# A change to a kernel

A Trainium2 kernel in Tile. Each change is traced through the code before it is run; then its result is given, and at the end why.

## The reference

~~~python
import numpy as np
def setup_inputs():
    num_nodes, num_edges, dim = 4096, 65536, 128
    src = np.random.randint(0, num_nodes, size=num_edges)
    dst = np.random.randint(0, num_nodes, size=num_edges)
    return {
        "node_features": np.random.randn(num_nodes, dim).astype(np.float32),
        "edge_index_src": src.astype(np.int32),
        "edge_index_dst": dst.astype(np.int32),
    }
def reference(node_features: np.ndarray, edge_index_src: np.ndarray,
              edge_index_dst: np.ndarray) -> np.ndarray:
    num_nodes, dim = node_features.shape
    output = np.zeros((num_nodes, dim), dtype=np.float32)
    for i in range(len(edge_index_src)):
        output[edge_index_dst[i]] += node_features[edge_index_src[i]]
    return output
import numpy as _np_drawn
_drawn = setup_inputs
def setup_inputs():
    _np_drawn.random.seed(219964988)
    return _drawn()
~~~

## The kernel

This version passes the check below.

~~~python
from contextlib import ExitStack
import concourse.bass as bass
import concourse.tile as tile
from concourse import bass_utils, mybir
from concourse._compat import with_exitstack
from concourse.masks import make_identity, make_lower_triangular
P = 128
F32 = mybir.dt.float32
BF16 = mybir.dt.bfloat16
I32 = mybir.dt.int32
U16 = mybir.dt.uint16
OP = mybir.AluOpType
AX = mybir.AxisListType
NB = 32
NCH = 24
NJ = 22
NH = NCH // 2
NQ = NCH // 4
QH = NQ // 2
CODE0 = 0x2000
ROW0 = P + (CODE0 >> 7)
KG = 8
GROUPS = (4, 8, 8, 4)
GE = 2
GB = 6
@with_exitstack
def kernel_body(
    ctx: ExitStack,
    tc: tile.TileContext,
    node_features: bass.AP,
    edge_index_src: bass.AP,
    edge_index_dst: bass.AP,
    out: bass.AP,
):
    nc = tc.nc
    N, D = node_features.shape
    E = edge_index_src.shape[0]
    T = E // P
    src32 = edge_index_src.tensor.reshape([E]).bitcast(I32)
    dst32 = edge_index_dst.tensor.reshape([E]).bitcast(I32)
    cst = ctx.enter_context(tc.tile_pool(name="cst", bufs=1))
    flagp = ctx.enter_context(tc.tile_pool(name="flagp", bufs=1))
    dram = ctx.enter_context(tc.tile_pool(name="dram", bufs=1, space=bass.MemoryType.DRAM))
    fmax = flagp.tile([P, 8], F32, name="fmax")
    flag_i = flagp.tile([1, 1], I32, name="flag_i")
    x3d = dram.tile([ROW0 + N, 3 * P], BF16, name="x3d")
    ident = cst.tile([P, P], F32, name="ident")
    make_identity(nc, ident[:])
    with ExitStack() as fast:
        fast.enter_context(tc.manual_schedule())
        _fast(fast, tc, node_features, src32, dst32, out, ident, fmax, flag_i, x3d, T)
    over = nc.values_load(flag_i[0:1, 0:1], min_val=0, max_val=1)
    with tc.If(over > 0):
        _general(tc, node_features, edge_index_src, edge_index_dst, out, ident)
def _fast(ctx, tc, X, src32, dst32, out, ident, fmax, flag_i, x3d, T):
    nc = tc.nc
    V, S, G, PE = nc.vector, nc.scalar, nc.gpsimd, nc.tensor
    COPY = mybir.ActivationFunctionType.Copy
    sb1 = ctx.enter_context(tc.tile_pool(name="sb1", bufs=1))
    sb2 = ctx.enter_context(tc.tile_pool(name="sb2", bufs=2))
    xg = ctx.enter_context(tc.tile_pool(name="xg", bufs=GB))
    ps = ctx.enter_context(tc.tile_pool(name="ps", bufs=2, space=bass.MemoryType.PSUM))
    NT = NCH * NJ
    raw = sb1.tile([P, 7 * NT], I32, name="raw", tag="c1")
    rawd = raw[:, :2 * NT].rearrange("p (t w) -> p t w", w=2)
    raws = raw[:, 2 * NT:4 * NT].rearrange("p (t w) -> p t w", w=2)
    blk_i = raw[:, 4 * NT:5 * NT]
    code_i = raw[:, 5 * NT:6 * NT]
    sblk_i = raw[:, 6 * NT:]
    nc.sync.dma_start(out=rawd[:, :T, :], in_=bass.AP(dst32, 0, [[2 * T, P], [2, T], [1, 2]]))
    nc.scalar.dma_start(out=raws[:, :T, :], in_=bass.AP(src32, 0, [[2 * T, P], [2, T], [1, 2]]))
    V.memset(rawd[:, T:, :], 4096)
    V.memset(raws[:, T:, :], 0)
    NX = 4
    BX = NB // NX
    xf = []
    for i in range(NX):
        xf.append(xg.tile([P, BX, P], F32, name="xf", tag="xg"))
        nc.sync.dma_start(out=xf[i][:], in_=X[i * BX * P:(i + 1) * BX * P, :].rearrange(
            "(s p) f -> p s f", p=P))
    identb = sb1.tile([P, P], BF16, name="identb")
    before = sb1.tile([P, P], BF16, name="before")
    ones = sb1.tile([P, P], BF16, name="ones")
    upto = sb1.tile([P, P], BF16, name="upto")
    iota = sb1.tile([P, P], U16, name="iota")
    iotas = sb1.tile([P, P], U16, name="iotas")
    zrow = sb1.tile([P, 3 * P], BF16, name="zrow")
    V.tensor_copy(out=identb[:], in_=ident[:])
    G.memset(ones[:], 1.0)
    G.affine_select(out=before[:], in_=ones[:], pattern=[[1, P]], base=0,
                    channel_multiplier=-1, compare_op=OP.is_gt, fill=0.0)
    G.affine_select(out=upto[:], in_=ones[:], pattern=[[-1, P]], base=0,
                    channel_multiplier=1, compare_op=OP.is_ge, fill=0.0)
    G.iota(iota[:], pattern=[[1, P]], base=0, channel_multiplier=0)
    G.iota(iotas[:], pattern=[[1, P]], base=CODE0 >> 7, channel_multiplier=0)
    psi = ps.tile([P, 2, P // 2], I32, name="psi", tag="psi", bufs=1)
    V.tensor_copy(out=psi[:, 0], in_=iota[:].bitcast(I32))
    V.tensor_copy(out=psi[:, 1], in_=iotas[:].bitcast(I32))
    piota, piotas = psi[:, 0].bitcast(U16), psi[:, 1].bitcast(U16)
    G.memset(zrow[:], 0.0)
    nc.sync.dma_start(out=x3d[:P, :], in_=zrow[:])
    nc.sync.dma_start(out=x3d[P:ROW0, :], in_=zrow[:ROW0 - P, :])
    p2b = [sb1.tile([P, NCH, P], BF16, name=f"p2b{i}") for i in range(2)]
    for t in p2b:
        G.memset(t[:, :NH, 64:], 0.0)
        G.memset(t[:, NH:, :64], 0.0)
    d_lo = rawd[:, :, 0]
    s_lo = raws[:, :, 0]
    kdh = [sb1.tile([P, NJ, NH], BF16, name=f"kd{h}") for h in range(2)]
    kb = sb1.tile([P, NQ, NJ, 4], BF16, name="kb")
    ka = sb1.tile([P, NQ, NJ, 4], U16, name="ka")
    V.tensor_single_scalar(out=blk_i, in_=d_lo, scalar=7, op=OP.logical_shift_right)
    for h in range(2):
        V.tensor_copy(out=kdh[h][:], in_=blk_i.rearrange("p (j c) -> p j c", c=NCH)[
            :, :, h * NH:(h + 1) * NH])
    oh1 = [sb1.tile([P, NJ, QH, NB, 4], BF16, name=f"oh1{h}", tag=f"o{h}") for h in range(2)]
    def oh1s(h):
        for b in range(NB):
            V.tensor_single_scalar(
                out=oh1[h][:].rearrange("p j q b l -> p (j q) b l")[:, :, b, :],
                in_=kdh[h][:].rearrange("p j (q l) -> p (j q) l", l=4),
                scalar=float(b), op=OP.is_equal)
    oh1s(0)
    V.tensor_scalar(out=code_i, in0=s_lo, scalar1=127, scalar2=7,
                    op0=OP.bitwise_and, op1=OP.logical_shift_left)
    V.scalar_tensor_tensor(out=code_i, in0=d_lo, scalar=127, in1=code_i,
                           op0=OP.bitwise_and, op1=OP.bitwise_or)
    V.tensor_single_scalar(out=sblk_i, in_=s_lo, scalar=7, op=OP.logical_shift_right)
    oh1s(1)
    def by_quad(t):
        return t.rearrange("p (j q l) -> p q j l", q=NQ, l=4)
    x3 = sb1.tile([P, NB, 3, P], BF16, name="x3")
    def x_part(i, v):
        part = x3[:, i * BX:(i + 1) * BX, v, :]
        S.activation(out=part, in_=xf[i][:], func=COPY, scale=-1.0)
        if v < 2:
            G.dma_start(out=xf[i][:], in_=part, accum_op=OP.add)
        else:
            at = ROW0 + i * BX * P
            nc.sync.dma_start(
                out=x3d[at:at + BX * P, :].rearrange("(s p) w -> p s w", p=P),
                in_=x3[:, i * BX:(i + 1) * BX, :, :].rearrange("p s v f -> p s (v f)"))
    for i in range(NX):
        x_part(i, 0)
    S.activation(out=kb[:], in_=by_quad(sblk_i), func=COPY, bias=1.0)
    S.activation(out=ka[:], in_=by_quad(code_i), func=COPY, bias=float(CODE0))
    kab = ka[:].bitcast(BF16)
    cum1 = [sb1.tile([P, NJ, QH, NB, 4], BF16, name=f"cum1{h}", tag=f"c{h}") for h in range(2)]
    def flat(t):
        return t[:].rearrange("p j q b l -> p j (q b l)")
    psb1 = ps.tile([P, 512], F32, name="psb1", tag="psA", bufs=3)
    for j in range(NJ):
        PE.matmul(out=psb1[:, :384], lhsT=before[:], rhs=flat(oh1[0])[:, j],
                  start=j == 0, stop=j == NJ - 1)
    S.copy(out=flat(cum1[0])[:, 0], in_=psb1[:, :384])
    def counts():
        c, o = flat(cum1[1]), flat(oh1[1])
        for j in range(NJ):
            psc = ps.tile([P, 512], F32, name="psc", tag="psA", bufs=3)
            todo = [(before, o[:, j])]
            if j >= 1:
                todo.append((ones, o[:, j - 1]))
            if j >= 2:
                todo += [(upto, o[:, j - 2]), (identb, c[:, j - 2])]
            for i, (w, rhs) in enumerate(todo):
                PE.matmul(out=psc[:, :384], lhsT=w[:], rhs=rhs, start=i == 0,
                          stop=i == len(todo) - 1)
            S.copy(out=c[:, j], in_=psc[:, :384])
            yield
    counting = counts()
    v1 = {}
    def spread1(q):
        v1[q] = sb2.tile([P, NJ, 2, NB, 4], BF16, name="v1", tag="t1")
        for k, key in ((0, kab), (1, kb[:])):
            V.tensor_tensor(out=v1[q][:, :, k], in0=oh1[q // QH][:, :, q % QH],
                            in1=key[:, q, :, None, :].to_broadcast([P, NJ, NB, 4]), op=OP.mult)
            yield
    rank1 = [sb1.tile([P, QH, 4, NJ, 2], BF16, name=f"rank1{h}") for h in range(2)]
    HJ = NJ // 2
    def ranks(h):
        for i in range(2):
            js = slice(i * HJ, (i + 1) * HJ)
            V.tensor_tensor(out=cum1[h][:, js], in0=cum1[h][:, js], in1=oh1[h][:, js], op=OP.mult)
            psr = ps.tile([P, 512], F32, name="psr", tag="psA", bufs=3)
            for b in range(NB):
                PE.matmul(out=psr[:, :HJ * NH], lhsT=identb[:],
                          rhs=cum1[h][:, js, :, b, :].rearrange("p j q l -> p (j q) l"),
                          start=b == 0, stop=b == NB - 1)
            for k in range(2):
                S.copy(out=rank1[h][:, :, :, js, k],
                       in_=psr[:, :HJ * NH].rearrange("p (j q l) -> p q l j", q=QH, l=4))
    def place(q):
        at = (q % 2 * QH + q // 2) * 4
        return slice(at, at + 4)
    sa = sb1.tile([P, NCH, NB], BF16, name="sa")
    sbk = sb1.tile([P, NCH, NB], BF16, name="sbk")
    def onehot(dst, keys2, n, m=P, io=None):
        io = (piota if io is None else io)[:, None, :m].to_broadcast([P, n, m])
        V.tensor_tensor(
            out=dst.rearrange("p i (m k) -> p i m k", k=2),
            in0=io.rearrange("p i (m k) -> p i m k", k=2),
            in1=keys2[:, :, None, :].to_broadcast([P, n, m // 2, 2]), op=OP.is_equal)
    def move1(q, meanwhile=lambda: None):
        psm = ps.tile([P, 512], F32, name="psm", tag="misc", bufs=1)
        for l in range(4):
            if l % 2 == 0:
                p1 = sb2.tile([P, 2, NJ, P], BF16, name="p1", tag="t2")
            onehot(p1[:, l % 2], rank1[q // QH][:, q % QH, l], NJ)
            js = [j for j in range(NJ) if j * NCH + q * 4 + l < T]
            for j in js:
                PE.matmul(out=psm[:, l * 64:(l + 1) * 64], lhsT=p1[:, l % 2, j, :],
                          rhs=v1[q][:, j, :, :, l].rearrange("p k b -> p (k b)"),
                          start=j == js[0], stop=j == js[-1])
            if l == 1:
                meanwhile()
        pv = psm[:, :256].rearrange("p (l k b) -> p l k b", l=4, k=2)
        S.copy(out=sa[:, place(q), :], in_=pv[:, :, 0, :])
        S.copy(out=sbk[:, place(q), :], in_=pv[:, :, 1, :])
    gidx = sb1.tile([P, NCH, KG], I32, name="gidx")
    gkey = sb1.tile([P, NCH, KG, 2], U16, name="gkey")
    gslo = sb1.tile([P, NCH, KG], U16, name="gslo")
    def gather_keys(q):
        cs = place(q)
        code = sa[:, cs, :KG].bitcast(U16)
        V.tensor_single_scalar(out=gslo[:, cs, :], in_=code, scalar=7, op=OP.logical_shift_right)
        V.tensor_single_scalar(out=gkey[:, cs, :, :], scalar=127, op=OP.bitwise_and,
                               in_=code[:, :, :, None].to_broadcast([P, 4, KG, 2]))
        V.scalar_tensor_tensor(out=gidx[:, cs, :], in0=sbk[:, cs, :KG], scalar=float(P),
                               in1=gslo[:, cs, :], op0=OP.mult, op1=OP.add)
    rows, psg, done = {}, {}, []
    def gather(d, q):
        t = xg.tile([P, 4, 3 * P], BF16, name="rows", tag="xg")
        for l in range(4):
            G.indirect_dma_start(
                out=t[:, l, :], out_offset=None, in_=x3d[:, :],
                in_offset=bass.IndirectOffsetOnAxis(ap=gidx[:, place(q).start + l, d:d + 1],
                                                    axis=0))
        rows[d, q] = t
    def gather_sum(d, q):
        oh = sb2.tile([P, 4, P], BF16, name="ohg", bufs=6)
        onehot(oh[:], gkey[:, place(q), d, :], 4)
        if q == 0:
            psg[d] = ps.tile([P, 512], F32, name="psg", tag="pso" if d == 1 else "psg",
                             bufs=2 if d == 1 else 1)
        t = rows.pop((d, q))
        for l in range(4):
            PE.matmul(out=psg[d][:, :3 * P], lhsT=oh[:, l, :], rhs=t[:, l, :],
                      start=q == 0 and l == 0, stop=q == NQ - 1 and l == 3)
        if q == NQ - 1:
            done.append((d, psg.pop(d)))
    def finish():
        for d, pso in done:
            res = sb2.tile([P, P], F32, name="res")
            V.tensor_reduce(out=res[:], in_=pso[:, :3 * P].rearrange("p (v f) -> p f v", v=3),
                            op=OP.add, axis=AX.X, negate=True)
            nc.sync.dma_start(out=out[d * P:(d + 1) * P, :], in_=res[:])
        done.clear()
    order = [(d, q) for q in range(NQ) for d in range(GE)]
    order += [(d, q) for d in range(GE, KG) for q in range(NQ)]
    issued, summed, ready = 0, 0, 0
    def issue(n):
        nonlocal issued
        while issued < min(n, ready):
            gather(*order[issued])
            issued += 1
    def add_up(n):
        nonlocal summed
        while summed < min(n, ready):
            issue(summed + GB)
            gather_sum(*order[summed])
            summed += 1
    def serve(q):
        nonlocal ready
        gather_keys(q)
        ready = GE * (q + 1)
        issue(summed + GB)
    def spread(q):
        for _ in spread1(q):
            pass
    spread(0)
    c, o = flat(cum1[0]), flat(oh1[0])
    fill = spread1(1)
    for j in range(1, NJ):
        V.tensor_tensor(out=c[:, j], in0=c[:, j - 1], in1=o[:, j - 1], op=OP.add)
        if j % 8 == 4:
            next(fill, None)
    for j in range(NJ):
        next(counting)
        if j % 4 == 3 and j // 4 < NX:
            x_part(j // 4, 1)
    ranks(0)
    for i in range(NX):
        x_part(i, 2)
    move1(0)
    move1(1, lambda: serve(0))
    spread(2)
    move1(2, lambda: serve(1))
    spread(3)
    ranks(1)
    serve(2)
    spread(4)
    move1(3)
    add_up(1)
    move1(4, lambda: serve(3))
    spread(5)
    add_up(3)
    move1(5, lambda: serve(4))
    for h in range(2):
        V.tensor_reduce(out=fmax[:, h:h + 1],
                        in_=rank1[h][:, :, :, :, 0].rearrange("p q l j -> p (q l) j"),
                        op=OP.max, axis=AX.XY)
    first = [KG + sum(GROUPS[:g]) for g in range(len(GROUPS))]
    keys2 = {}
    def pass2(g):
        d0, gd = first[g], GROUPS[g]
        g4 = gd // 4
        shape = [P, NCH, g4, NB, 4]
        if g == 0:
            both = sb1.tile([P, 2] + shape[1:], BF16, name="vc2", tag="o1")
            v2, cum2 = both[:, 0], both[:, 1]
            oh2 = sb1.tile(shape, BF16, name="oh2", tag="o0")[:]
        else:
            oh2 = sb1.tile(shape, BF16, name="oh2", tag="c0")[:]
            v2 = sb1.tile(shape, BF16, name="v2", tag="c1")[:]
            cum2 = sb1.tile(shape, BF16, name="cum2", tag="o0")[:]
        ds = slice(d0, d0 + gd)
        W = NB * gd
        def flat2(t):
            return t.rearrange("p c i s k -> p c (i s k)")
        for s in range(NB):
            V.tensor_single_scalar(
                out=oh2[:, :, :, s, :], in_=sbk[:, :, ds].rearrange("p c (i k) -> p c i k", k=4),
                scalar=float(s + 1), op=OP.is_equal)
        yield
        psb = ps.tile([P, 512], F32, name="psb", tag="misc", bufs=1)
        for h in range(2):
            for c in range(NH):
                PE.matmul(out=psb[:, h * W:(h + 1) * W], lhsT=before[:],
                          rhs=flat2(oh2)[:, h * NH + c], start=c == 0, stop=c == NH - 1)
        for h in range(2):
            S.copy(out=flat2(cum2)[:, h * NH], in_=psb[:, h * W:(h + 1) * W])
        yield
        for i in range(g4):
            V.tensor_tensor(out=v2[:, :, i], in0=oh2[:, :, i], op=OP.mult,
                            in1=sa[:, :, None, d0 + 4 * i:d0 + 4 * i + 4].to_broadcast(
                                [P, NCH, NB, 4]))
        cums = flat2(cum2).rearrange("p (h c) w -> p h c w", h=2)
        ohs2 = flat2(oh2).rearrange("p (h c) w -> p h c w", h=2)
        for c in range(1, NH):
            V.tensor_tensor(out=cums[:, :, c], in0=cums[:, :, c - 1], in1=ohs2[:, :, c - 1],
                            op=OP.add)
        yield
        yield
        V.tensor_tensor(out=flat2(cum2), in0=flat2(cum2), in1=flat2(oh2), op=OP.mult)
        yield
        psr = ps.tile([P, 512], F32, name="psr2", tag="misc", bufs=1)
        for s in range(NB):
            PE.matmul(out=psr[:, :NCH * gd], lhsT=identb[:],
                      rhs=cum2[:, :, :, s, :].rearrange("p c i k -> p (c i) k"),
                      start=s == 0, stop=s == NB - 1)
        rank2 = sb2.tile([P, gd, NCH, 2], BF16, name="rank2")
        for k in range(2):
            S.copy(out=rank2[:, :, :, k],
                   in_=psr[:, :NCH * gd].rearrange("p (c d) -> p d c", d=gd))
        yield
        pa = sb2.tile([P, gd, NB], BF16, name="pa")
        slo2 = sb2.tile([P, gd, NB, 2], U16, name="slo2")
        dlo2 = sb2.tile([P, gd, NB, 2], U16, name="dlo2")
        keys2[g] = (slo2, dlo2)
        per = 2 if g == 0 else gd
        ps2 = None
        for i in range(0, gd, 2):
            for d in range(i, i + 2):
                for h in range(2):
                    cs = slice(h * NH, (h + 1) * NH)
                    onehot(p2b[d % 2][:, cs, h * 64:h * 64 + 64], rank2[:, d, cs], NH, 64)
            yield
            if i % per == 0:
                ps2 = ps.tile([P, 512], F32, name="ps2", tag="misc", bufs=1)
            for d in range(i, i + 2):
                for c in range(NCH):
                    PE.matmul(out=ps2[:, d % per * NB:(d % per + 1) * NB],
                              lhsT=p2b[d % 2][:, c, :], rhs=v2[:, c, d // 4, :, d % 4],
                              start=c == 0, stop=c == NCH - 1)
            if (i + 2) % per == 0:
                ds = slice(i + 2 - per, i + 2)
                S.copy(out=pa[:, ds], in_=ps2[:, :per * NB].rearrange("p (d s) -> p d s", d=per))
            yield
            if (i + 2) % per == 0:
                pau = pa[:, ds].bitcast(U16).rearrange("p d s -> p (d s)")[:, :, None].to_broadcast(
                    [P, per * NB, 2])
                V.tensor_single_scalar(out=slo2[:, ds].rearrange("p d s k -> p (d s) k"), in_=pau,
                                       scalar=7, op=OP.logical_shift_right)
                V.tensor_single_scalar(out=dlo2[:, ds].rearrange("p d s k -> p (d s) k"), in_=pau,
                                       scalar=127, op=OP.bitwise_and)
        V.tensor_reduce(out=fmax[:, 2 + g:3 + g], in_=rank2[:, :, :, 0], op=OP.max, axis=AX.XY)
    def onehots(g, i):
        oh = sb2.tile([P, 2, NB, P], BF16, name="oh", tag="t2")
        for k, io in ((0, piotas), (1, piota)):
            onehot(oh[:, k], keys2[g][k][:, i], NB, io=io)
        return oh[:, 0], oh[:, 1]
    def blocks(k, oh, a):
        psa = ps.tile([P, 512], F32, name="psa", tag="psA", bufs=3)
        for i in range(4):
            s = k * 4 + i
            PE.matmul(out=psa[:, i * P:(i + 1) * P], lhsT=oh[0][:, s, :], rhs=oh[1][:, s, :],
                      start=True, stop=True)
        S.copy(out=a[:, k * 4:k * 4 + 4, :], in_=psa[:].rearrange("p (s m) -> p s m", s=4))
    def product(k, a, pso):
        for s in range(k * 4, k * 4 + 4):
            PE.matmul(out=pso[:, :3 * P], lhsT=a[:, s, :],
                      rhs=x3[:, s, :, :].rearrange("p v f -> p (v f)"),
                      start=s == 0, stop=s == NB - 1)
    def on(g, n=1):
        for _ in range(n):
            next(gens.get(g, iter(())), None)
    gens = {g: pass2(g) for g in range(len(GROUPS))}
    on(0)
    on(0)
    on(1)
    serve(5)
    on(1)
    on(0, 3)
    on(0)
    on(1)
    add_up(7)
    on(0)
    on(0)
    on(1, 2)
    on(0)
    ready = len(order)
    add_up(9)
    prev = None
    n0 = summed
    slot, slots = 0, sum(GROUPS)
    for g, gd in enumerate(GROUPS):
        for i in range(gd):
            oh = onehots(g, i)
            finish()
            if (g, i) == (0, 0):
                on(0)
                on(0)
            on(g + 1)
            a = sb2.tile([P, NB, P], BF16, name="a", tag="t1")
            pso = ps.tile([P, 512], F32, name="pso", tag="pso")
            for k in range(8):
                blocks(k, oh, a)
                if prev is not None:
                    product(k, prev[1], prev[2])
            if prev is not None:
                done.append((prev[0], prev[2]))
            on(g + 1)
            if g == 0 and i in (1, 2):
                on(g + 1, 2)
            slot += 1
            add_up(n0 + (len(order) - n0) * slot // slots)
            prev = (first[g] + i, a, pso)
        on(g + 1, 99)
    finish()
    for k in range(8):
        product(k, prev[1], prev[2])
    done.append((prev[0], prev[2]))
    finish()
    V.tensor_single_scalar(out=fmax[:, :2], in_=fmax[:, :2], scalar=-64.0, op=OP.add)
    fall = sb1.tile([P, 1], F32, name="fall")
    V.tensor_reduce(out=fall[:], in_=fmax[:, :2 + len(GROUPS)], op=OP.max, axis=AX.X)
    psf = ps.tile([P, 512], F32, name="psf", tag="misc", bufs=1)
    PE.transpose(out=psf[:1, :P], in_=fall[:], identity=ident[:])
    fone = sb1.tile([1, 1], F32, name="fone")
    V.tensor_reduce(out=fone[:], in_=psf[:1, :P], op=OP.max, axis=AX.X)
    V.tensor_single_scalar(out=flag_i[:], in_=fone[:], scalar=63.5, op=OP.is_gt)
def _general(tc, X, edge_src, edge_dst, out, ident):
    nc = tc.nc
    N, D = X.shape
    E = edge_src.shape[0]
    with ExitStack() as ctx:
        sb = ctx.enter_context(tc.tile_pool(name="gsb", bufs=1))
        ps = ctx.enter_context(tc.tile_pool(name="gps", bufs=1, space=bass.MemoryType.PSUM))
        strictL = sb.tile([P, P], F32, name="strictL")
        make_lower_triangular(nc, strictL[:], val=1.0, diag=False)
        zt = sb.tile([P, D], F32, name="zt")
        nc.vector.memset(zt[:], 0.0)
        for i in range(N // P):
            nc.gpsimd.dma_start(out=out[i * P:(i + 1) * P, :], in_=zt[:])
        idx = []
        for name, e in (("src", edge_src), ("dst", edge_dst)):
            h = e.tensor.reshape([E]).bitcast(I32)
            idx.append(bass.AP(h, 0, [[2 * P, E // P], [2, P], [1, 1]]))
        with tc.For_i(0, E // P, 1) as j:
            src_col = sb.tile([P, 1], I32, name="src_col")
            dst_col = sb.tile([P, 1], I32, name="dst_col")
            nc.gpsimd.dma_start(out=src_col[:], in_=idx[0][bass.ds(j, 1)].rearrange("o p w -> (o p) w"))
            nc.gpsimd.dma_start(out=dst_col[:], in_=idx[1][bass.ds(j, 1)].rearrange("o p w -> (o p) w"))
            rows = sb.tile([P, D], F32, name="rows")
            nc.gpsimd.indirect_dma_start(
                out=rows[:], out_offset=None, in_=X[:, :],
                in_offset=bass.IndirectOffsetOnAxis(ap=src_col[:, :1], axis=0))
            dst_f = sb.tile([P, 1], F32, name="dst_f")
            nc.vector.tensor_copy(out=dst_f[:], in_=dst_col[:])
            dst_t = ps.tile([P, P], F32, name="dst_t")
            nc.tensor.transpose(out=dst_t[:], in_=dst_f[:].to_broadcast([P, P]), identity=ident[:])
            dst_row = sb.tile([P, P], F32, name="dst_row")
            nc.vector.tensor_copy(out=dst_row[:], in_=dst_t[:])
            same = sb.tile([P, P], F32, name="same")
            nc.vector.tensor_tensor(out=same[:], in0=dst_f[:].to_broadcast([P, P]),
                                    in1=dst_row[:], op=OP.is_equal)
            earlier = sb.tile([P, P], F32, name="earlier")
            nc.vector.tensor_tensor(out=earlier[:], in0=same[:], in1=strictL[:], op=OP.mult)
            cnt = sb.tile([P, 1], F32, name="cnt")
            nc.vector.tensor_reduce(out=cnt[:], in_=earlier[:], op=OP.add, axis=AX.X)
            first = sb.tile([P, 1], F32, name="first")
            nc.vector.tensor_single_scalar(out=first[:], in_=cnt[:], scalar=0.0, op=OP.is_equal)
            sums = ps.tile([P, D], F32, name="sums")
            nc.tensor.matmul(out=sums[:], lhsT=same[:], rhs=rows[:], start=True, stop=True)
            m = sb.tile([P, D], F32, name="m")
            nc.vector.tensor_copy(out=m[:], in_=sums[:])
            use_f = sb.tile([P, 1], F32, name="use_f")
            nc.vector.tensor_scalar(out=use_f[:], in0=dst_f[:], scalar1=float(-N), scalar2=None,
                                    op0=OP.add)
            nc.vector.tensor_scalar(out=use_f[:], in0=use_f[:], scalar1=first[:, :1],
                                    scalar2=float(N), op0=OP.mult, op1=OP.add)
            use = sb.tile([P, 1], I32, name="use")
            nc.vector.tensor_copy(out=use[:], in_=use_f[:])
            nc.gpsimd.indirect_dma_start(
                out=out[:, :], out_offset=bass.IndirectOffsetOnAxis(ap=use[:, :1], axis=0),
                in_=m[:], in_offset=None, compute_op=OP.add, bounds_check=N - 1,
                oob_is_err=False)
_INS = ['node_features', 'edge_index_src', 'edge_index_dst']
_OUTS = [((4096, 128), 'float32')]
def kernel(**inputs):
    import numpy as _np
    import concourse.bacc as _bacc
    import concourse.tile as _tile
    from concourse import mybir as _mybir
    from concourse.bass_utils import run_bass_kernel_spmd as _run
    nc = _bacc.Bacc("TRN2", target_bir_lowering=False, num_devices=1)
    arrays, args = {}, []
    for name in _INS:
        a = _np.ascontiguousarray(inputs[name])
        if a.dtype.kind in "iu":
            a = a.astype(_np.int64)
        arrays[f"in_{name}_dram"] = a
        args.append(nc.dram_tensor(f"in_{name}_dram", a.shape, _mybir.dt.from_np(a.dtype), kind="ExternalInput").ap())
    for i, (shape, dtype) in enumerate(_OUTS):
        dt = _mybir.dt.from_np(_np.dtype(dtype))
        args.append(nc.dram_tensor(f"out_{i}_dram", shape, dt, kind="ExternalOutput").ap())
    with _tile.TileContext(nc) as tc:
        kernel_body(tc, *args)
    r = _run(nc, [arrays], core_ids=[0])
    got = tuple(r.results[0][f"out_{i}_dram"] for i in range(len(_OUTS)))
    return got[0]
~~~

## The check

Each version is built for the chip and then run in the instruction-level simulator with its race detector on. The run must end, and the outputs must be finite and agree with the reference within bounds. A version can fail by a data race, a semaphore race, a deadlock, NaN or inf, wrong values, a read of memory that it has not written, or a refusal by the build. The simulator fills memory that was never written with NaN and refuses most reads of bytes that still belong to an earlier tile. Tile gives a tile its slot at its first write; tiles of one tag take their slots in the order in which the code first writes them, while other ready work may be reordered; a deadlock over slots is found when the kernel is built.

## Change 1, to the kernel above

~~~diff
--- before.py
+++ after.py
@@ -19,6 +19,7 @@
 QH = NQ // 2
 CODE0 = 0x2000
 ROW0 = P + (CODE0 >> 7)
+BIG = 4096.0
 KG = 8
 GROUPS = (4, 8, 8, 4)
 GE = 2
@@ -41,7 +42,7 @@
     cst = ctx.enter_context(tc.tile_pool(name="cst", bufs=1))
     flagp = ctx.enter_context(tc.tile_pool(name="flagp", bufs=1))
     dram = ctx.enter_context(tc.tile_pool(name="dram", bufs=1, space=bass.MemoryType.DRAM))
-    fmax = flagp.tile([P, 8], F32, name="fmax")
+    fmax = flagp.tile([P, 16], F32, name="fmax")
     flag_i = flagp.tile([1, 1], I32, name="flag_i")
     x3d = dram.tile([ROW0 + N, 3 * P], BF16, name="x3d")
     ident = cst.tile([P, P], F32, name="ident")
@@ -56,6 +57,7 @@
     nc = tc.nc
     V, S, G, PE = nc.vector, nc.scalar, nc.gpsimd, nc.tensor
     COPY = mybir.ActivationFunctionType.Copy
+    RELU = mybir.ActivationFunctionType.Relu
     sb1 = ctx.enter_context(tc.tile_pool(name="sb1", bufs=1))
     sb2 = ctx.enter_context(tc.tile_pool(name="sb2", bufs=2))
     xg = ctx.enter_context(tc.tile_pool(name="xg", bufs=GB))
@@ -81,7 +83,8 @@
     identb = sb1.tile([P, P], BF16, name="identb")
     before = sb1.tile([P, P], BF16, name="before")
     ones = sb1.tile([P, P], BF16, name="ones")
-    upto = sb1.tile([P, P], BF16, name="upto")
+    early = sb1.tile([P, P], BF16, name="early")
+    minus = sb1.tile([P, 1], F32, name="minus")
     iota = sb1.tile([P, P], U16, name="iota")
     iotas = sb1.tile([P, P], U16, name="iotas")
     zrow = sb1.tile([P, 3 * P], BF16, name="zrow")
@@ -89,8 +92,9 @@
     G.memset(ones[:], 1.0)
     G.affine_select(out=before[:], in_=ones[:], pattern=[[1, P]], base=0,
                     channel_multiplier=-1, compare_op=OP.is_gt, fill=0.0)
-    G.affine_select(out=upto[:], in_=ones[:], pattern=[[-1, P]], base=0,
-                    channel_multiplier=1, compare_op=OP.is_ge, fill=0.0)
+    G.affine_select(out=early[:], in_=before[:], pattern=[[1, P]], base=0,
+                    channel_multiplier=-1, compare_op=OP.not_equal, fill=BIG)
+    G.memset(minus[:], -BIG)
     G.iota(iota[:], pattern=[[1, P]], base=0, channel_multiplier=0)
     G.iota(iotas[:], pattern=[[1, P]], base=CODE0 >> 7, channel_multiplier=0)
     psi = ps.tile([P, 2, P // 2], I32, name="psi", tag="psi", bufs=1)
@@ -104,31 +108,30 @@
     for t in p2b:
         G.memset(t[:, :NH, 64:], 0.0)
         G.memset(t[:, NH:, :64], 0.0)
+    NL = NJ * 4
     d_lo = rawd[:, :, 0]
     s_lo = raws[:, :, 0]
-    kdh = [sb1.tile([P, NJ, NH], BF16, name=f"kd{h}") for h in range(2)]
-    kb = sb1.tile([P, NQ, NJ, 4], BF16, name="kb")
-    ka = sb1.tile([P, NQ, NJ, 4], U16, name="ka")
-    V.tensor_single_scalar(out=blk_i, in_=d_lo, scalar=7, op=OP.logical_shift_right)
-    for h in range(2):
-        V.tensor_copy(out=kdh[h][:], in_=blk_i.rearrange("p (j c) -> p j c", c=NCH)[
-            :, :, h * NH:(h + 1) * NH])
-    oh1 = [sb1.tile([P, NJ, QH, NB, 4], BF16, name=f"oh1{h}", tag=f"o{h}") for h in range(2)]
-    def oh1s(h):
-        for b in range(NB):
-            V.tensor_single_scalar(
-                out=oh1[h][:].rearrange("p j q b l -> p (j q) b l")[:, :, b, :],
-                in_=kdh[h][:].rearrange("p j (q l) -> p (j q) l", l=4),
-                scalar=float(b), op=OP.is_equal)
-    oh1s(0)
-    V.tensor_scalar(out=code_i, in0=s_lo, scalar1=127, scalar2=7,
-                    op0=OP.bitwise_and, op1=OP.logical_shift_left)
-    V.scalar_tensor_tensor(out=code_i, in0=d_lo, scalar=127, in1=code_i,
-                           op0=OP.bitwise_and, op1=OP.bitwise_or)
-    V.tensor_single_scalar(out=sblk_i, in_=s_lo, scalar=7, op=OP.logical_shift_right)
-    oh1s(1)
+    kd = [sb1.tile([P, NL, 2], U16, name=f"kd{q}") for q in range(NQ)]
+    kb = sb1.tile([P, NQ, NL, 2], BF16, name="kb")
+    ka = sb1.tile([P, NQ, NL, 2], U16, name="ka")
+    kab = ka[:].bitcast(BF16)
     def by_quad(t):
         return t.rearrange("p (j q l) -> p q j l", q=NQ, l=4)
+    def dst_keys(q):
+        V.tensor_single_scalar(
+            out=kd[q][:].rearrange("p (j l) k -> p j l k", l=4),
+            in_=by_quad(d_lo)[:, q, :, :, None].to_broadcast([P, NJ, 4, 2]),
+            scalar=7, op=OP.logical_shift_right)
+    def codes():
+        V.tensor_scalar(out=code_i, in0=s_lo, scalar1=127, scalar2=7,
+                        op0=OP.bitwise_and, op1=OP.logical_shift_left)
+        V.scalar_tensor_tensor(out=code_i, in0=d_lo, scalar=127, in1=code_i,
+                               op0=OP.bitwise_and, op1=OP.bitwise_or)
+        V.tensor_single_scalar(out=sblk_i, in_=s_lo, scalar=7, op=OP.logical_shift_right)
+        for t, v, bias in ((ka, code_i, CODE0), (kb, sblk_i, 1)):
+            for k in range(2):
+                S.activation(out=t[:, :, :, k].rearrange("p q (j l) -> p q j l", l=4),
+                             in_=by_quad(v), func=COPY, bias=float(bias))
     x3 = sb1.tile([P, NB, 3, P], BF16, name="x3")
     def x_part(i, v):
         part = x3[:, i * BX:(i + 1) * BX, v, :]
@@ -140,79 +143,80 @@
             nc.sync.dma_start(
                 out=x3d[at:at + BX * P, :].rearrange("(s p) w -> p s w", p=P),
                 in_=x3[:, i * BX:(i + 1) * BX, :, :].rearrange("p s v f -> p s (v f)"))
-    for i in range(NX):
-        x_part(i, 0)
-    S.activation(out=kb[:], in_=by_quad(sblk_i), func=COPY, bias=1.0)
-    S.activation(out=ka[:], in_=by_quad(code_i), func=COPY, bias=float(CODE0))
-    kab = ka[:].bitcast(BF16)
-    cum1 = [sb1.tile([P, NJ, QH, NB, 4], BF16, name=f"cum1{h}", tag=f"c{h}") for h in range(2)]
-    def flat(t):
-        return t[:].rearrange("p j q b l -> p j (q b l)")
-    psb1 = ps.tile([P, 512], F32, name="psb1", tag="psA", bufs=3)
-    for j in range(NJ):
-        PE.matmul(out=psb1[:, :384], lhsT=before[:], rhs=flat(oh1[0])[:, j],
-                  start=j == 0, stop=j == NJ - 1)
-    S.copy(out=flat(cum1[0])[:, 0], in_=psb1[:, :384])
-    def counts():
-        c, o = flat(cum1[1]), flat(oh1[1])
-        for j in range(NJ):
-            psc = ps.tile([P, 512], F32, name="psc", tag="psA", bufs=3)
-            todo = [(before, o[:, j])]
-            if j >= 1:
-                todo.append((ones, o[:, j - 1]))
-            if j >= 2:
-                todo += [(upto, o[:, j - 2]), (identb, c[:, j - 2])]
-            for i, (w, rhs) in enumerate(todo):
-                PE.matmul(out=psc[:, :384], lhsT=w[:], rhs=rhs, start=i == 0,
-                          stop=i == len(todo) - 1)
-            S.copy(out=c[:, j], in_=psc[:, :384])
-            yield
-    counting = counts()
-    v1 = {}
-    def spread1(q):
-        v1[q] = sb2.tile([P, NJ, 2, NB, 4], BF16, name="v1", tag="t1")
-        for k, key in ((0, kab), (1, kb[:])):
-            V.tensor_tensor(out=v1[q][:, :, k], in0=oh1[q // QH][:, :, q % QH],
-                            in1=key[:, q, :, None, :].to_broadcast([P, NJ, NB, 4]), op=OP.mult)
-            yield
-    rank1 = [sb1.tile([P, QH, 4, NJ, 2], BF16, name=f"rank1{h}") for h in range(2)]
-    HJ = NJ // 2
-    def ranks(h):
-        for i in range(2):
-            js = slice(i * HJ, (i + 1) * HJ)
-            V.tensor_tensor(out=cum1[h][:, js], in0=cum1[h][:, js], in1=oh1[h][:, js], op=OP.mult)
-            psr = ps.tile([P, 512], F32, name="psr", tag="psA", bufs=3)
-            for b in range(NB):
-                PE.matmul(out=psr[:, :HJ * NH], lhsT=identb[:],
-                          rhs=cum1[h][:, js, :, b, :].rearrange("p j q l -> p (j q) l"),
-                          start=b == 0, stop=b == NB - 1)
-            for k in range(2):
-                S.copy(out=rank1[h][:, :, :, js, k],
-                       in_=psr[:, :HJ * NH].rearrange("p (j q l) -> p q l j", q=QH, l=4))
-    def place(q):
-        at = (q % 2 * QH + q // 2) * 4
-        return slice(at, at + 4)
-    sa = sb1.tile([P, NCH, NB], BF16, name="sa")
-    sbk = sb1.tile([P, NCH, NB], BF16, name="sbk")
+    oh1, sums, rank1, v1 = {}, {}, {}, {}
     def onehot(dst, keys2, n, m=P, io=None):
         io = (piota if io is None else io)[:, None, :m].to_broadcast([P, n, m])
         V.tensor_tensor(
             out=dst.rearrange("p i (m k) -> p i m k", k=2),
             in0=io.rearrange("p i (m k) -> p i m k", k=2),
             in1=keys2[:, :, None, :].to_broadcast([P, n, m // 2, 2]), op=OP.is_equal)
-    def move1(q, meanwhile=lambda: None):
+    def oh1q(q):
+        return oh1[q // 2][:, q % 2]
+    def oh1s(q):
+        if q % 2 == 0:
+            oh1[q // 2] = sb1.tile([P, 2, NL, NB], BF16, name="oh1", tag=f"o{q // 2}")
+        onehot(oh1q(q), kd[q][:], NL, NB)
+        pst = ps.tile([P, 512], F32, name="pst", tag="pso")
+        for j in range(NJ):
+            PE.matmul(out=pst[:, j:j + 1],
+                      lhsT=oh1q(q)[:, 4 * j:4 * j + 4, :].rearrange("p l b -> p (l b)"),
+                      rhs=ones[:, :1], start=True, stop=True)
+        sums[q] = pst
+    def scan(q):
+        pst = sums[q]
+        sums[q] = sb2.tile([P, NJ], BF16, name="sums")
+        V.tensor_tensor_scan(out=sums[q][:], data0=ones[:, :NJ], data1=pst[:, :NJ], initial=0.0,
+                             op0=OP.mult, op1=OP.add)
+    def counts(q):
+        cum = sb1.tile([P, NB, NL], BF16, name="cum", tag=f"c{q % 2}")
+        for j0 in range(0, NJ, 4):
+            n = min(4, NJ - j0)
+            psc = ps.tile([P, 512], F32, name="psc", tag="psA", bufs=3)
+            PE.matmul(out=psc[:, :n * P], lhsT=early[:],
+                      rhs=oh1q(q)[:, 4 * j0:4 * (j0 + n), :].rearrange("p t b -> p (t b)"),
+                      start=True, stop=j0 + n == 1)
+            for j in range(max(j0, 1), j0 + n):
+                PE.matmul(out=psc[:, (j - j0) * P:(j - j0 + 1) * P],
+                          lhsT=sums[q][:, j - 1:j].to_broadcast([P, P]), rhs=identb[:],
+                          start=False, stop=j == j0 + n - 1)
+            S.activation(out=cum[:, :, 4 * j0:4 * (j0 + n)], func=RELU, bias=minus[:],
+                         in_=psc[:, :n * P].rearrange("p (t b) -> p b t", b=NB))
+            yield
+        psr = ps.tile([P, 512], F32, name="psr", tag="pso")
+        for b in range(NB):
+            PE.matmul(out=psr[:, :NL], lhsT=identb[:], rhs=cum[:, b, :],
+                      start=b == 0, stop=b == NB - 1)
+        rank1[q] = sb1.tile([P, 4, NJ, 2], BF16, name=f"rank1{q}")
+        for k in range(2):
+            S.copy(out=rank1[q][:, :, :, k], in_=psr[:, :NL].rearrange("p (j l) -> p l j", l=4))
+    def count(q, n=99):
+        for _ in range(n):
+            next(counting[q], None)
+    counting = [counts(q) for q in range(NQ)]
+    def spread1(q):
+        v1[q] = sb2.tile([P, NL, 2, NB], BF16, name="v1", tag="t1")
+        for k, key in ((0, kab), (1, kb[:])):
+            V.tensor_tensor(
+                out=v1[q][:, :, k, :].rearrange("p t (b k) -> p t b k", k=2),
+                in0=oh1q(q).rearrange("p t (b k) -> p t b k", k=2),
+                in1=key[:, q, :, None, :].to_broadcast([P, NL, NB // 2, 2]), op=OP.mult)
+    def place(q):
+        at = (q % 2 * QH + q // 2) * 4
+        return slice(at, at + 4)
+    sa = sb1.tile([P, NCH, NB], BF16, name="sa")
+    sbk = sb1.tile([P, NCH, NB], BF16, name="sbk")
+    def move1(q, meanwhile=lambda i: None):
         psm = ps.tile([P, 512], F32, name="psm", tag="misc", bufs=1)
         for l in range(4):
             if l % 2 == 0:
                 p1 = sb2.tile([P, 2, NJ, P], BF16, name="p1", tag="t2")
-            onehot(p1[:, l % 2], rank1[q // QH][:, q % QH, l], NJ)
-            js = [j for j in range(NJ) if j * NCH + q * 4 + l < T]
-            for j in js:
+            n = len([j for j in range(NJ) if j * NCH + q * 4 + l < T])
+            onehot(p1[:, l % 2, :n], rank1[q][:, l, :n], n)
+            meanwhile(l)
+            for j in range(n):
                 PE.matmul(out=psm[:, l * 64:(l + 1) * 64], lhsT=p1[:, l % 2, j, :],
-                          rhs=v1[q][:, j, :, :, l].rearrange("p k b -> p (k b)"),
-                          start=j == js[0], stop=j == js[-1])
-            if l == 1:
-                meanwhile()
+                          rhs=v1[q][:, 4 * j + l].rearrange("p k b -> p (k b)"),
+                          start=j == 0, stop=j == n - 1)
         pv = psm[:, :256].rearrange("p (l k b) -> p l k b", l=4, k=2)
         S.copy(out=sa[:, place(q), :], in_=pv[:, :, 0, :])
         S.copy(out=sbk[:, place(q), :], in_=pv[:, :, 1, :])
@@ -277,38 +281,45 @@
     def spread(q):
         for _ in spread1(q):
             pass
-    spread(0)
-    c, o = flat(cum1[0]), flat(oh1[0])
-    fill = spread1(1)
-    for j in range(1, NJ):
-        V.tensor_tensor(out=c[:, j], in0=c[:, j - 1], in1=o[:, j - 1], op=OP.add)
-        if j % 8 == 4:
-            next(fill, None)
-    for j in range(NJ):
-        next(counting)
-        if j % 4 == 3 and j // 4 < NX:
-            x_part(j // 4, 1)
-    ranks(0)
-    for i in range(NX):
-        x_part(i, 2)
-    move1(0)
-    move1(1, lambda: serve(0))
-    spread(2)
-    move1(2, lambda: serve(1))
-    spread(3)
-    ranks(1)
-    serve(2)
-    spread(4)
-    move1(3)
-    add_up(1)
-    move1(4, lambda: serve(3))
-    spread(5)
-    add_up(3)
-    move1(5, lambda: serve(4))
-    for h in range(2):
-        V.tensor_reduce(out=fmax[:, h:h + 1],
-                        in_=rank1[h][:, :, :, :, 0].rearrange("p q l j -> p (q l) j"),
-                        op=OP.max, axis=AX.XY)
+    for q in range(3):
+        dst_keys(q)
+    oh1s(0)
+    codes()
+    oh1s(1)
+    x_part(0, 0)
+    scan(0)
+    count(0)
+    x_part(1, 0)
+    for q in range(3, NQ):
+        dst_keys(q)
+    scan(1)
+    oh1s(2)
+    spread1(0)
+    x_part(2, 0)
+    count(1)
+    x_part(3, 0)
+    scan(2)
+    def during(q):
+        def step(l):
+            if q + 2 < NQ:
+                count(q + 2, 2 if l < 3 else 99)
+            if l < NX and q in (0, 1):
+                x_part(l, q + 1)
+        return step
+    for q in range(NQ):
+        move1(q, during(q))
+        if q + 3 < NQ:
+            oh1s(q + 3)
+        if q + 1 < NQ:
+            spread1(q + 1)
+        if q + 3 < NQ:
+            scan(q + 3)
+        if q < NQ - 1:
+            serve(q)
+        if q >= 3:
+            add_up(2 * q - 5)
+    for q in range(NQ):
+        V.tensor_reduce(out=fmax[:, q:q + 1], in_=rank1[q][:, :, :, 0], op=OP.max, axis=AX.XY)
     first = [KG + sum(GROUPS[:g]) for g in range(len(GROUPS))]
     keys2 = {}
     def pass2(g):
@@ -316,13 +327,13 @@
         g4 = gd // 4
         shape = [P, NCH, g4, NB, 4]
         if g == 0:
-            both = sb1.tile([P, 2] + shape[1:], BF16, name="vc2", tag="o1")
+            both = sb1.tile([P, 2] + shape[1:], BF16, name="vc2", tag="o0")
             v2, cum2 = both[:, 0], both[:, 1]
-            oh2 = sb1.tile(shape, BF16, name="oh2", tag="o0")[:]
+            oh2 = sb1.tile(shape, BF16, name="oh2", tag="o1")[:]
         else:
             oh2 = sb1.tile(shape, BF16, name="oh2", tag="c0")[:]
             v2 = sb1.tile(shape, BF16, name="v2", tag="c1")[:]
-            cum2 = sb1.tile(shape, BF16, name="cum2", tag="o0")[:]
+            cum2 = sb1.tile(shape, BF16, name="cum2", tag="o1")[:]
         ds = slice(d0, d0 + gd)
         W = NB * gd
         def flat2(t):
@@ -393,7 +404,7 @@
                                        scalar=7, op=OP.logical_shift_right)
                 V.tensor_single_scalar(out=dlo2[:, ds].rearrange("p d s k -> p (d s) k"), in_=pau,
                                        scalar=127, op=OP.bitwise_and)
-        V.tensor_reduce(out=fmax[:, 2 + g:3 + g], in_=rank2[:, :, :, 0], op=OP.max, axis=AX.XY)
+        V.tensor_reduce(out=fmax[:, NQ + g:NQ + 1 + g], in_=rank2[:, :, :, 0], op=OP.max, axis=AX.XY)
     def onehots(g, i):
         oh = sb2.tile([P, 2, NB, P], BF16, name="oh", tag="t2")
         for k, io in ((0, piotas), (1, piota)):
@@ -461,9 +472,9 @@
         product(k, prev[1], prev[2])
     done.append((prev[0], prev[2]))
     finish()
-    V.tensor_single_scalar(out=fmax[:, :2], in_=fmax[:, :2], scalar=-64.0, op=OP.add)
+    V.tensor_single_scalar(out=fmax[:, :NQ], in_=fmax[:, :NQ], scalar=-64.0, op=OP.add)
     fall = sb1.tile([P, 1], F32, name="fall")
-    V.tensor_reduce(out=fall[:], in_=fmax[:, :2 + len(GROUPS)], op=OP.max, axis=AX.X)
+    V.tensor_reduce(out=fall[:], in_=fmax[:, :NQ + len(GROUPS)], op=OP.max, axis=AX.X)
     psf = ps.tile([P, 512], F32, name="psf", tag="misc", bufs=1)
     PE.transpose(out=psf[:1, :P], in_=fall[:], identity=ident[:])
     fone = sb1.tile([1, 1], F32, name="fone")
~~~

### Trace

1. The diff, hunk by hunk.
 - `BIG = 4096.0` is new; `fmax` grows to 16 columns; `RELU` is named.
 - `upto` gives way to `early` (bf16) and `minus` ([P,1] fp32).
 - `kd`, `kb`, `ka` become per-quad pairs; `dst_keys` and `codes` read `raw` (tag c1).
 - `oh1` becomes three tiles [P,2,88,32], tags o0, o1, o2. `pst` and `psr` use PSUM tag pso; `psc` uses psA; `sums` is a bf16 tile; `cum` uses c0 and c1.
 - `rank1` becomes six tiles; `spread1` and `move1` are rewritten.
 - The driver is reordered: `x_part`, `count`, `serve`, `add_up`.
 - `pass2` swaps tags o0 and o1; the `fmax` columns shift to `NQ + g`.

2. `early`. `affine_select` keeps `before` where m - p is not 0 and writes 4096 on the diagonal. Hence early[p,m] is 1 for p<m, 4096 for p=m, else 0, all exact in bf16. `minus` is memset on Pool before its first read. This closes.

3. Keys. `dst_keys` shifts int32 words by 7 into U16: real blocks are 0..31 and the pad 4096 gives 32. `onehot(oh1q(q), kd[q][:], NL, NB)` compares U16 iota 0..31 in PSUM with U16 keys in SBUF over [P,88,16,2], so only one tensor input is in PSUM. A pad matches nothing. `codes` writes both k slots of `ka` and `kb` before `spread1(0)`. This closes.

4. Totals. `pst[:, j:j+1]` takes lhsT of 4*32 = 128 columns and `ones[:, :1]`, giving on partition (l,b) the count at j. Each has `start=True`; the Trainium skill's PSUM page says this clears bits and not data, so the earlier columns survive, and no column accumulates later. The scan computes 1*state + data1, so column j holds the inclusive total. Totals average about 22*128/32 = 88 and stay exact in bf16 up to 256.

5. Ranks. For j0=0, the first matmul covers 512 columns, one 2 KiB bank. Then j=1..3 add `sums[:, j-1]` broadcast as lhsT against the identity: out[m,n] = S[n], the carry for (l,b)=n. For j0=8 the carries are columns 7..10. For j0=20, n=2, 256 columns, carries 19 and 20, stop at j=21. Could the first block, which never gets `stop`, be wrong? The same page says `last_mm` has no observable effect, and its value is complete after the first matmul. Relu(x - 4096) is the rank for a member and 0 otherwise, provided the count is below 4096. Summing over 32 blocks gives one rank. This closes.

6. The `count` generators. There are six yields for j0 = 0,4,...,20, then the psr part. `during(q)` steps 2,2,2 and then 99, so quad q+2 is finished inside `move1(q)`. `count(2)` follows `scan(2)`; `count(3)` runs in move1(1) after `oh1s(3)` and `scan(3)`; `count(5)` runs in move1(3) after `scan(5)`. No generator reads an unset `sums`.

7. Slots of pso, two of them. First writes are pst0, pst1, psr0 (pst0 was read by scan(0)), pst2 (pst1 was read by scan(1)), psr1, psr2, pst3, psr3 and so on. Each predecessor is drained earlier in the code. psr5 comes in move1(3); the d=1 `psg` is first written in add_up(3) after move1(4), so no cycle forms. Banks: psi 1, psA 3, misc 1, pso 2, psg 1, total 8.

8. SBUF tags. `cum` of quad 1 takes c1 from `raw`; the last readers, `dst_keys(5)` and `codes`, come before count(1). o2 adds 11264 bytes, while o0 falls 16896 to 12288, o1 16896 to 12288, c0 16896 to 12288 and c1 16896 to 14784: together 15936 less. `kd`, `kb`, `ka` add a few KiB. Growth is small.

9. `move1`. n is 22 for q=0,1 (504+4q+l < 512) and 21 for later quads. `p1[:, l % 2, :n]` is written for exactly the j read. `v1[q][:, 4*j+l]` is 64 columns. `spread1(q+1)` precedes move1(q+1). This closes.

10. The x3d producers. The only writer of rows from ROW0 up is `x_part(i, 2)`: `nc.sync.dma_start(out=x3d[at:at + BX * P, :]...)`. The start sequence issues `x_part(0..3, 0)` only. In the loop, `if l < NX and q in (0, 1): x_part(l, q + 1)` gives v=1 during move1(0) and v=2 during move1(1).

11. The x3d readers. Does `serve(0)` gather before that? The loop body for q=0 is move1(0, during(0)), oh1s(3), spread1(1), scan(3), then `serve(q)`. In it ready=2 and issue(6) runs to min(6,2)=2, so gather(0,0) and gather(1,0) are issued. Each has four indirect DMAs with `in_=x3d[:, :]`. Their index is sbk*128 + slo, where sbk is the source block plus 1 and slo carries 64, so a real edge gives 128 + 64 + src, at or above ROW0 = 192. At this point only the `zrow` stores to rows 0..191 have been issued.

12. Can a dependency repair that? Tile tracks accesses in traced order. The writes come later in the trace, in move1(1), so they are held behind the gathers as write-after-read; nothing makes the gathers wait for them. Under `manual_schedule` the traced order stands too. The removed code had `for i in range(NX): x_part(i, 2)` before `move1(0)`, and that order has gone.

13. Consequence. With 65536 random edges, columns d=0 and d=1 hold real edges on most partitions, so the gathers fetch DRAM rows nobody wrote, which the simulator fills with NaN. Those rows feed `gather_sum(0,0)` and `(1,0)`; NaN times a zero one-hot is still NaN, so blocks 0 and 1 of the output are NaN if nothing stops the run sooner.

14. Weighing. Ranks, slots and banks close. The early gather is certain on every schedule. Its cause is a read of unwritten DRAM; since x3d is a live tile with no earlier owner, the forecast is that it shows as NaN on the way, with a plain unwritten-read report as the alternative.

Verdict before the run: it produces NaN or inf (chance of passing: 5 in 100).

### Result

The version was refused by the build.

~~~text
AssertionError: tensor_scalar: the bit-vector op pair op0=logical_shift_right, op1=bypass needs in0 and out of the same dtype, got in0 dt.int32 and out dt.uint16 (the compiler back end: "TSP bitVec op cannot do cast, so input/output dtype must match")
  line 559, in kernel: kernel_body(tc, *args)
  line 52, in kernel_body: _fast(fast, tc, node_features, src32, dst32, out, ident, fmax, flag_i, x3d, T)
  line 285, in _fast: dst_keys(q)
  line 121, in dst_keys: V.tensor_single_scalar(
~~~

## Trying a fix

The message names `tensor_scalar` with `logical_shift_right` and then `bypass`: such a pair cannot cast, so input and output need one dtype. Its call is `V.tensor_single_scalar` in the new `dst_keys`, which shifts the int32 `d_lo` straight into the `U16` tile `kd[q]`. The first call of `dst_keys` stops the build. The passing kernel shifted into the int32 `blk_i` and cast with `V.tensor_copy`. A repair can supply that split again; `blk_i` still lies free in `raw`, and the duplicated `U16` layout stays. The other printed bitwise calls keep their dtype. A second fault, found by steps 10 to 12, lies behind this one: `serve(0)` gathers from `x3d` before `x_part(i, 2)` stores its rows. Those four stores have to come between `move1(0)` and `serve(0)`.

~~~diff
--- before.py
+++ after.py
@@ -118,9 +118,9 @@
     def by_quad(t):
         return t.rearrange("p (j q l) -> p q j l", q=NQ, l=4)
+    V.tensor_single_scalar(out=blk_i, in_=d_lo, scalar=7, op=OP.logical_shift_right)
     def dst_keys(q):
-        V.tensor_single_scalar(
+        V.tensor_copy(
             out=kd[q][:].rearrange("p (j l) k -> p j l k", l=4),
-            in_=by_quad(d_lo)[:, q, :, :, None].to_broadcast([P, NJ, 4, 2]),
-            scalar=7, op=OP.logical_shift_right)
+            in_=by_quad(blk_i)[:, q, :, :, None].to_broadcast([P, NJ, 4, 2]))
     def codes():
         V.tensor_scalar(out=code_i, in0=s_lo, scalar1=127, scalar2=7,
@@ -304,5 +304,5 @@
             if q + 2 < NQ:
                 count(q + 2, 2 if l < 3 else 99)
-            if l < NX and q in (0, 1):
+            if l < NX and q == 0:
                 x_part(l, q + 1)
         return step
@@ -315,4 +315,7 @@
         if q + 3 < NQ:
             scan(q + 3)
+        if q == 0:
+            for i in range(NX):
+                x_part(i, 2)
         if q < NQ - 1:
             serve(q)
~~~

The shift now stays in int32 and only the copy casts, with values 0 to 32 that `U16` holds exactly. All six copies precede `count(1)`, which takes tag c1 from `raw`, and no space is added. Every `x3d` row is stored before the first gather in traced order, and each `xf` is read before a gather can take its slot. What remains is the unproven rest of the change, chiefly `tensor_tensor_scan` and the first block of `psc`, which has no `stop`. Chance of passing: 77 in 100.

The patched version passed the check.

The build now accepts the change and the check passes, in the simulator and not on a chip. The patch cures the refused shift by casting separately, which gives up the fused shift and cast. Its other hunk gives up running the v=2 parts beside `move1(1)`. The four stores did not have to follow `move1(0)`, as the try says: each need only follow its v=1 part and come before `serve(0)`. Holding the first `serve` until after `move1(1)` was another repair. No run tested that hunk alone, so its need rests on the printed order.

## Why change 1 failed

The deciding rule is the build's own: a bit-vector `tensor_scalar` cannot cast, so its input and output need one dtype. It is applied while the kernel is traced, before any schedule or data exists, so the small value range offers no excuse. What protected these lines before the change was `blk_i`: the shift stayed inside I32 there, and an ordinary `V.tensor_copy` did the conversion into `kdh`.

On a chip. The build refuses this version, so no program exists and nothing reaches a chip.

The trace in hindsight. Step 3 went wrong. It wrote "`dst_keys` shifts int32 words by 7 into U16" and closed on the value range, assuming that a shift may change dtype as an arithmetic operation may. It had both dtypes and did not check whether the operation may cast. The removed lines gave the hint, with a shift and a conversion as two instructions. The bitwise calls in `gather_keys`, the `slo2` shift and the `dlo2` mask likewise keep U16 to U16. The Trainium skill's page on DVE scalar operands says that bit-vector mode passes raw bits, which fits an operation that does not convert.

Steps 10 to 12 name a second fault, and the printed order supports it, yet the NaN of step 13 was never run. The patched version does not have it: there the four `x_part(i, 2)` calls come before `serve(0)`. Step 14 forecast NaN from that fault, but the build refusal comes before any run.

The slot order of step 7 and the 15936 bytes of step 8 recount correctly. Step 8's "Growth is small" does not: with 11264 bytes for o2 and 3168 more for `kd`, `kb` and `ka`, these tiles shrink by 1504 bytes per partition.

To carry over. When a change fuses a shift or mask with a later cast, compare the dtypes of `in0` and `out` of each bit-vector `tensor_scalar`, which `V.tensor_single_scalar` also builds: by the build's rule they must match, however small the values are.
